# A change to a kernel

A Trainium2 kernel in raw Bass. Each change is traced through the code before it is run; then its result is given, and at the end why.

## The inputs

From the reference program:

~~~python
D_MODEL = 1024
BATCH = 1
SEQ = 512
DEPTH = 2
CHUNK = 64
MEM_LEN = 256
SGU_BLOCK = 128
A_GROUPS = 4
A_WIDTH = D_MODEL // 2
A_GROUP_DIM = A_WIDTH // A_GROUPS
POOL_WINDOWS = (2, 4, 8, 16)
B_WIDTH = D_MODEL // 2
B_GROUP_DIM = B_WIDTH // len(POOL_WINDOWS)
C_WIDTH = D_MODEL
CONV_K = 3
XATTN_HEADS = 4
XATTN_HEAD_DIM = D_MODEL // XATTN_HEADS
D_FF = ((8 * D_MODEL // 3 + 127) // 128) * 128
FFN_CONV_K = 3
LN_EPS = 1e-5
DEEPNORM_ALPHA = (2 * DEPTH) ** 0.25
DEEPNORM_BETA = (8 * DEPTH) ** -0.25
N_EVEN = (DEPTH + 1) // 2
N_ODD = DEPTH // 2
DEPTH_2 = 1
HEAD_DIM = 64
D_RWKV = 512
D_ATT = 512
D_MIX = D_RWKV + D_ATT
N_RWKV_HEADS = D_RWKV // HEAD_DIM
N_ATT_HEADS = D_ATT // HEAD_DIM
LORA_W = 64
LORA_A = 64
N_LEFT_CHUNKS = 8
BAND = (N_LEFT_CHUNKS + 1) * CHUNK
REL_CLIP = 128
N_REL = CHUNK + REL_CLIP
RMS_EPS = 1e-6
GN_EPS = 64e-5
D_SHIFT = 4 * D_RWKV + LORA_W + LORA_A
D_IN = D_SHIFT + 4 * D_ATT
_drawn_inputs = setup_inputs
def setup_inputs(seed=0):
    out = dict(first_inputs(seed))
    for name, value in second_inputs(seed + 1).items():
        if name != "x":
            out[name + "_2"] = value
    return out
def setup_inputs(seed=0):
    import zlib
    import numpy as np
    out = dict(_drawn_inputs(seed))
    spreads = {}
    factors = {'sgu_ln_g': 7.416,
     'sgu_ln_b': 8.0,
     'sgu_b': 2.964,
     'ffn_conv_b': 8.0,
     'b_ada_2': 4.616,
     'w2_2': 5.457,
     'k_k_2': 39.01,
     'k_a_2': 6.187,
     'lnx_g_2': 4.535,
     'lnx_b_2': 26.996,
     'q_norm_g_2': 8.0,
     'k_norm_g_2': 8.0,
     'rel_bias_2': 6.832}
    for name, (base, spread) in spreads.items():
        noise = np.random.default_rng([zlib.crc32(name.encode()), seed]).standard_normal(out[name].shape)
        drawn = base * np.exp(spread * noise) if base else spread * noise
        out[name] = jnp.asarray(drawn.astype(out[name].dtype))
    for name, factor in factors.items():
        out[name] = (out[name] * factor).astype(out[name].dtype)
    return out
~~~

## The kernel

This version passes the check below. Parts that the changes do not touch are left out, as marked.

~~~python
from contextlib import ExitStack
import concourse.bass as bass
from concourse import mybir
F = mybir.dt.float32
FR = mybir.dt.float32r
ALU = mybir.AluOpType
ACT = mybir.ActivationFunctionType
AX = mybir.AxisListType
P = 128
D = 1024
T = 512
DFF = 2816
ALPHA = 4.0 ** 0.25
NR = 4
NH = 5
# ... lines 16 to 27 left out
        self.sem, self.step, self.engine, self.latest = sem, step, engine, latest
        self.counted, self.values, self.n = counted, {}, 0
    def up(self, *names):
        self.n += self.step
        for name in names:
            self.values[name] = self.n
        self.latest[self.engine] = (self.sem, self.n)
        return self.sem, self.step
    def at(self, name):
        return self.sem, 1 if self.counted is None else self.counted[name]
class Banks:
# ... lines 39 to 47 left out
    def tile(self, name):
        return self.tiles[self.place[name]]
    def vacant(self, name):
        old = self.former[name]
        if old is None or self.counted is None:
            return []
        return [self.counted[old]]
    def empties(self, name, sig, *events):
        got = sig.up(*events)
        self.values[name] = (sig.sem, sig.n)
        return got
def build(nc, I, out):
    with ExitStack() as ctx:
        def sb(name, shape, dt=F):
            return ctx.enter_context(nc.sbuf_tensor(name, shape, dt))
        XR = sb("XR", [P, 4, D])
        RAW = [sb(f"RAW{i}", [P, 2, 512]) for i in range(NR)]
        GB = sb("GB", [P, 2048])
# ... lines 66 to 70 left out
        SCR = sb("SCR", [P, 3136])
        CST = sb("CST", [P, 144])
        VEC = sb("VEC", [P, 384])
        SM = sb("SM", [P, 256])
        with ExitStack() as operands:
            XH, XL = [operands.enter_context(nc.sbuf_tensor(name, [P, 8, T], FR)) for name in ("XH", "XL")]
# ... lines 77 to 95 left out
        for engines in (None, nc):
            latest, sigs = {}, {}
            def sig(name, engine, step=1):
                if name not in sigs:
                    sigs[name] = Sig(semaphore(name), step, engine, latest, counted and counted[0][name])
# ... lines 101 to 115 left out
def programs(nc, I, out, sig, ps, latest, XR, XH, XL, RAW, WH, WL, VH, VL, MH, ML, GB, BIG, BIGR, LATE, LATER, LAST, SCR, SCRR, CST,
             VEC, SM, d_x, d_g, d_b, d_rel, d_sum, d_tok):
    ident = CST[:, 0:128]
    invc = CST[:, 128:144]
    nhalf = SM[:, 0:32]
    stats = SM[:, 64:112].rearrange("p (t j s) -> p t j s", t=4, j=2)
    mv = SM[:, 112:120].rearrange("p (t s) -> p t s", s=2)
    vr, rs = SM[:, 120:124], SM[:, 124:128]
# ... lines 124 to 139 left out
        at, got = 0, []
# ... lines 141 to 144 left out
    def w_block(stage, w, c0, n=512, rows=1024):
# ... lines 146 to 148 left out
    def w_columns(stage, w, c0, n, wide=128):
# ... lines 150 to 215 left out
            w_values(1, 0)
        w_fast(l)
    for name, c0, n in (("k", 512, 512), ("w", 2048, 128), ("r", 0, 512), ("v", 1024, 512), ("aq", 2176, 512),
                        ("ak", 2688, 512), ("g", 1536, 512), ("av", 3200, 512), ("ag", 3712, 512)):
        (w_block if name in ("k", "aq", "ak", "av") else w_columns)(("in2", name), I["w_in_2"][0], c0, n)
    for b in range(2):
        w_block(("out2", b), I["w_out_2"][0], 512 * b)
# ... lines 223 to 229 stand in the diff
        return RAW[raw_of[i]]
    def halves_of(i):
        return WH[half_of[i]], WL[half_of[i]]
    def columns(x, n=128):
        return x[:, :, :].rearrange("p a (b n) -> p (a b) n", n=n)
    w_in = [sig(f"w_in{i}", "dma", 16) for i in range(NR)]
    w_hi, w_lo = sig("w_hi", "A"), sig("w_lo", "V")
    gemm, turn = sig("gemm", "PE"), sig("turn", "PE")
    x_hi, x_lo = sig("x_hi", "A"), sig("x_lo", "V")
# ... lines 239 to 244 left out
    kv_out = sig("kv_out", "A")
    start_v = sig("start_v", "V")
    ln_v, ln_g = sig("ln_v", "V"), sig("ln_g", "G")
    mix_pe, mix_a, mix_v, mix_g = sig("mix_pe", "PE"), sig("mix_a", "A"), sig("mix_v", "V"), sig("mix_g", "G")
    xa_pe, xa_a, xa_v = sig("xa_pe", "PE"), sig("xa_a", "A"), sig("xa_v", "V")
    ffn_a, ffn_v = sig("ffn_a", "A"), sig("ffn_v", "V")
    ada_pe, ada_v, ada_g = sig("ada_pe", "PE"), sig("ada_v", "V"), sig("ada_g", "G")
    c_a = sig("c_act", "A")
    sum_in = {name: [sig(f"sum_{name}{g}", "dma", 16) for g in range(2)] for name in ("t1", "t2", "t3", "t4")}
    tok_out, tok_in = sig("tok_out", "dma", 16), [sig(f"tok_in{i}", "dma", 16) for i in range(3)]
    dn_a = sig("dn_a", "A")
    made = {"hi": 0, "lo": 0, "w": 0}
    def hi_to(e, n):
        while made["hi"] < min(n, n_chunks):
            i = made["hi"]
            w = chunks[i][1]
            e.wait_ge(*w_in[raw_of[i]].at(i))
            if before(half_of, i) is not None:
                e.wait_ge(*gemm.at(("used", before(half_of, i))))
            if half_of[i] > 2 and i >= n_out2:
                e.wait_ge(*x_lo.at(("y2", 7)))
            e.activation(halves_of(i)[0][:, :, 0:w], raw(i)[:, :, 0:w], ACT.Copy).then_inc(*w_hi.up(i))
            made["hi"] += 1
    def lo_to(e, n):
        while made["lo"] < min(n, n_chunks):
            i = made["lo"]
            w = chunks[i][1]
            wh, wl = halves_of(i)
            e.wait_ge(*w_hi.at(i))
            e.tensor_tensor(wl[:, :, 0:w], raw(i)[:, :, 0:w], wh[:, :, 0:w].bitcast(F),
                            ALU.subtract).then_inc(*w_lo.up(i))
            made["lo"] += 1
# ... lines 277 to 295 left out
        return e.matmul(o, ll, rh, start=False, stop=stop)
    def xa_x(kt, t):
        return XH[:, kt, 128 * t:128 * t + 128], XL[:, kt, 128 * t:128 * t + 128]
    def gemm_t(e, stage, nm, ntok=T, side=None, ready=None, order=(0, 1, 2, 3)):
        i0 = first[stage]
        bs = [ps.take((stage, m)) for m in range(nm)]
        for c in range(4):
# ... lines 303 to 308 stand in the diff
                        e.wait_ge(*w)
# ... lines 310 to 316 stand in the diff
                    if kt == 7:
                        r.then_inc(*gemm.up((stage, m), *[("used", i)] * (m == nm - 1)))
                    elif m == nm - 1 and k == 1:
                        r.then_inc(*gemm.up(("used", i)))
                if side and m == 1:
                    side()
            if side:
                side()
        ps.back(*[(stage, m) for m in order[:nm]])
    def gemm_c(e, stage, nm, side=None, per=2, each=iter(())):
        for m in range(nm):
            i = first[stage] + m
            wh, wl = [columns(w) for w in halves_of(i)]
            b = ps.take((stage, m))
            e.wait_ge(*w_lo.at(i))
            for w in ps.vacant((stage, m)):
                e.wait_ge(*w)
            for kt in range(8):
                r = mm3(e, b[:, :], wh[:, kt, :], wl[:, kt, :], XH[:, kt, :], XL[:, kt, :], kt == 0, kt == 7)
                if kt == 7:
                    r.then_inc(*gemm.up((stage, m), ("used", i)))
                next(each, None)
                if side and (kt + 1) % (8 // per) == 0:
                    side()
            ps.back((stage, m))
    def keys_pe(e, l, *parts, ready=None):
        for n in parts:
            i = first["kvk", l, n]
            wh, wl = [columns(w) for w in halves_of(i)]
            b = ps.take(("kvk", l, n))
            e.wait_ge(*w_lo.at(i))
            for w in ps.vacant(("kvk", l, n)):
                e.wait_ge(*w)
            for kt in range(8):
                if ready:
                    e.wait_ge(*ready(kt))
                r = mm3(e, b[:, 0:256], wh[:, kt, :], wl[:, kt, :], MH[:, kt, :], ML[:, kt, :], kt == 0, kt == 7)
            r.then_inc(*gemm.up(("kvk", l, n), ("used", i)))
            ps.back(("kvk", l, n))
    def values_pe(e, l, n):
        bs = [ps.take(("kvv", l, n, t)) for t in range(2)]
        for c in range(2):
            i = first["kvv", l, n] + c
            wh, wl = [columns(w, 256) for w in halves_of(i)]
            e.wait_ge(*w_lo.at(i))
            for t in range(2):
                if c == 0:
                    for w in ps.vacant(("kvv", l, n, t)):
                        e.wait_ge(*w)
                ts = slice(128 * t, 128 * t + 128)
                for k in range(4):
                    kt = 4 * c + k
                    r = mm3(e, bs[t][:, 0:256], MH[:, kt, ts], ML[:, kt, ts], wh[:, k, :], wl[:, k, :], kt == 0, kt == 7)
                if c:
                    r.then_inc(*gemm.up(("kvv", l, n, t), *[("used", i)] * t))
                elif t:
                    r.then_inc(*gemm.up(("used", i)))
        ps.back(("kvv", l, n, 0), ("kvv", l, n, 1))
    def keys_act(e, l, *parts):
        for n in parts:
            hi_to(e, first["kvk", l, n] + 1)
            e.wait_ge(*gemm.at(("kvk", l, n)))
            e.activation(KT[:, n, :], ps.tile(("kvk", l, n))[:, 0:256], ACT.Copy).then_inc(
                *ps.empties(("kvk", l, n), kv_out, ("k", l, n)))
    def values_act(e, l, n):
        hi_to(e, first["kvv", l, n] + 2)
        for t in range(2):
            e.wait_ge(*gemm.at(("kvv", l, n, t)))
            e.activation(VT[:, t, 256 * n:256 * n + 256], ps.tile(("kvv", l, n, t))[:, 0:256], ACT.Copy).then_inc(
                *ps.empties(("kvv", l, n, t), kv_out, ("v", l, n, t)))
    def gemm_late(e, stage, nm, turned, order=(0, 1, 2, 3), fill=None):
        i0 = first[stage]
        bs = [ps.take((stage, m)) for m in range(nm)]
        for half in range(2):
            if half and fill:
                fill()
            e.wait_ge(*x_lo.at((turned, 2 * half + 1, 1)))
            cs = slice(256 * half, 256 * half + 256)
            for c in range(4):
                i = i0 + c
                wh, wl = halves_of(i)
                if half == 0:
                    e.wait_ge(*w_lo.at(i))
                for m in range(nm):
# ... lines 401 to 403 left out
                    for k in range(2):
                        kt = 2 * c + k
                        ms = slice(128 * m, 128 * m + 128)
                        r = mm3(e, bs[m][:, cs], wh[:, k, ms], wl[:, k, ms], XH[:, kt, cs], XL[:, kt, cs],
                                kt == 0, kt == 7)
                        if half and kt == 7:
                            r.then_inc(*gemm.up((stage, m), *[("used", i)] * (m == nm - 1)))
                        elif half and m == nm - 1 and k == 1:
                            r.then_inc(*gemm.up(("used", i)))
                if half == 0 and c in (0, 2):
                    t = 2 + c // 2
                    e.wait_ge(*ln_v.at((turned, t)))
                    turn_pe(e, turned, t)
        ps.back(*[(stage, m) for m in order])
    def gemm_n(e, stage, xs, nc4, nt=4, final=None, ready=None, side=None):
        i0 = first[stage]
        bs = [ps.take((stage, t)) for t in range(nt)]
        cut = nc4 - 4 if final else nc4
        def part(c, t):
            i = i0 + c
            wh, wl = halves_of(i)
# ... lines 425 to 429 left out
            for k in range(2):
                kt = 2 * c + k
                if ready and t == 0:
                    e.wait_ge(*ready(kt))
                xh, xl = xs(kt, t)
                r = mm3(e, bs[t][:, :], xh, xl, wh[:, k, :], wl[:, k, :], kt == 0, kt == 2 * nc4 - 1)
            if c == nc4 - 1:
                r.then_inc(*gemm.up((stage, t), *[("used", i)] * (t == nt - 1)))
            elif t == nt - 1:
                r.then_inc(*gemm.up(("used", i)))
# ... lines 440 to 463 left out
    def turn_act(e, n, t, hi=XH, halves=(0, 1)):
        for q in halves:
            e.wait_ge(*turn.at((n, t, q)))
            e.activation(hi[:, 4 * q:4 * q + 4, 128 * t:128 * t + 128], k4(ps.tile((n, t, q))[:, :]),
                         ACT.Copy).then_inc(*x_hi.up((n, t, q)))
    def turn_dve(e, n, t, hi=XH, lo=XL, halves=(0, 1)):
        for q in halves:
            e.wait_ge(*x_hi.at((n, t, q)))
            e.tensor_tensor(lo[:, 4 * q:4 * q + 4, 128 * t:128 * t + 128], k4(ps.tile((n, t, q))[:, :]),
                            hi[:, 4 * q:4 * q + 4, 128 * t:128 * t + 128].bitcast(F),
                            ALU.subtract).then_inc(*ps.empties((n, t, q), x_lo, (n, t, q)))
# ... lines 475 to 485 left out
        keys_pe(e, 0, 0, ready=lambda kt: x_lo.at(("mem", 1, kt // 4)))
# ... lines 487 to 520 left out
        e.activation(ca, cc, ACT.Tanh, scale=0.5).then_inc(*c_a.up("tanh"))
# ... lines 522 to 541 left out
        e.tensor_scalar(ca, ca, 0.5, 0.5, ALU.mult, ALU.add).then_inc(*start_v.up("half"))
# ... lines 543 to 550 left out
        at = {
            "fcw0": I["ffn_conv_w"][0].rearrange("k (m c) -> (k m) c", c=P),
            "fcw1": I["ffn_conv_w"][1].rearrange("k (m c) -> (k m) c", c=P),
            "ccw": I["c_conv_w"][0].rearrange("k (m c) -> (k m) c", c=P),
            "fcb0": wide(I["ffn_conv_b"][0:1]), "fcb1": wide(I["ffn_conv_b"][1:2]),
            "rk": I["r_k_2"][0].rearrange("(a b) c -> a (b c)", b=2),
# ... lines 557 to 912 left out
    def cross_act(e, l, turned):
# ... lines 914 to 931 left out
        def scores(h):
            i = h % 3
            for tp in range(2):
# ... lines 935 to 938 left out
                for t in (2 * tp, 2 * tp + 1):
                    r = e.activation(Pm[i][:, t, :], v[:, t % 2, :], ACT.Exp, scale=0.0625, bias=mx[:, i, t:t + 1],
                                     accum_out=sm[:, i, t:t + 1])
# ... lines 942 to 1031 left out
    mod = SM[:, 148:172]
# ... lines 1033 to 1179 left out
        e.tensor_tensor(hT[:, j, :], gc[i], ps.tile((("up", l, nb), i))[:, :], ALU.mult).then_inc(
            *ps.empties((("up", l, nb), i), ffn_v, ("h", l, j)))
# ... lines 1182 to 1202 left out
        e.tensor_tensor(a21, a21, a22, ALU.subtract).then_inc(*ffn_v.up(("s1", l, k)))
# ... lines 1204 to 1261 left out
    def item_hi(e, l, n):
# ... lines 1263 to 1265 left out
        elif name == "C":
            for a in range(2 * k, 2 * k + pair(k)):
                e.wait_ge(*x_lo.at(("item", l, ITEMS.index(("A", a)))))
        elif RINGED.index(n) < 8:
            e.wait_ge(*gemm.at((("up", l, 10), 3)))
        else:
            e.wait_ge(*gemm.at(("used", first["ffn", l] + item_last(RINGED[RINGED.index(n) - 8]))))
        if name == "A":
            e.wait_ge(*ffn_v.at(("s1", l, k)))
# ... lines 1275 to 1279 left out
        e.activation(item_view(n, item_home(l, n)[0]), item_from(n), ACT.Copy).then_inc(*x_hi.up(("item", l, n)))
    def item_lo(e, l, n):
        e.wait_ge(*x_hi.at(("item", l, n)))
        hi, lo = item_home(l, n)
        e.tensor_tensor(item_view(n, lo), item_from(n), item_view(n, hi).bitcast(F), ALU.subtract).then_inc(
# ... lines 1285 to 1326 left out
    def down_pe(e, l):
        n, i0 = ("ffn", l), first["ffn", l]
# ... lines 1329 to 1334 left out
        def ready(m):
            e.wait_ge(*x_lo.at(("item", l, m)))
        def product(key, m, at, i, k, start, stop):
            wh, wl = halves_of(i)
            xh, xl = operand(m, at)
            return mm3(e, ps.tile(key)[:, :], xh, xl, wh[:, k, :], wl[:, k, :], start, stop)
        for s, (name, k) in enumerate(ITEMS[0:22]):
            e.wait_ge(*w_lo.at(i0 + s))
# ... lines 1343 to 1357 left out
        def part(name, q, u):
            i, m, key = i0 + FAST.index((name, q)), ITEMS.index((name.upper(), q)), ("down", l, {"c": 2, "d": 3, "e": 4}[name], u)
            if u == 0:
                e.wait_ge(*w_lo.at(i))
                ready(m)
            if q == 0:
                ps.take(key)
                for w in ps.vacant(key):
# ... lines 1366 to 1369 left out
            names = [key] * (q == 5) + [("used", i)] * u
            if names:
                r.then_inc(*gemm.up(*names))
        def behind(t):
            if l == 0:
                e.wait_ge(*ln_v.at((n, t)))
# ... lines 1376 to 1391 left out
    def items_at(s):
        got = [s + 8] if s < 14 else []
        got += [ITEMS.index(("C", q)) for q, at in enumerate((2, 6, 10, 13, 16, 18)) if at == s]
        got += [ITEMS.index(("D", q)) for q, at in enumerate((14, 16, 17, 19, 22, 23)) if at == s]
        return got + [ITEMS.index(("E", q)) for q, at in enumerate((24, 26, 28, 29, 30, 31)) if at == s]
    def down_act(e, l):
        n, i0 = ("ffn", l), first["ffn", l]
        limit = n_in2 if l else n_chunks
# ... lines 1400 to 1404 left out
        for s in range(34):
            if s == 20:
                for u in range(2):
                    e.wait_ge(*gemm.at(("down", l, 1, u)))
                    e.activation(U[u], ps.tile(("down", l, 1, u))[:, :], ACT.Copy).then_inc(
                        *ps.empties(("down", l, 1, u), dn_a, ("u", l, u)))
            hi_to(e, min(i0 + s + 1 + NH, limit))
            for m in items_at(s):
                item_hi(e, l, m)
        if l == 0:
# ... lines 1415 to 1430 stand in the diff
        def x(t, j):
            return XR[:, t, 512 * j:512 * j + 512]
        def stats_of(t, j):
            e.bn_stats(stats[:, t, j, :], x(t, j)).then_inc(*ln_v.up((n, t, j, "stats")))
        def scaled(t, j, src):
            return e.scalar_tensor_tensor(out=x(t, j), in0=x(t, j), scalar=ALPHA, in1=src, op0=ALU.mult, op1=ALU.add)
        def add(p, t, j):
            key = ("down", l, p, t % 2)
            e.tensor_tensor(x(t, j), x(t, j), ps.tile(key)[:, :], ALU.add).then_inc(*ps.empties(key, ln_v, (n, t, j)))
            e.wait_ge(*ln_v.at((n, t, j)))
        def row(t):
            u = t % 2
            if t < 2:
                e.wait_ge(*gemm.at(("down", l, 3, u)))
                e.wait_ge(*ln_v.at((n, "x12", u)))
                add(3, t, 1)
                stats_of(t, 1)
            else:
                e.wait_ge(*gemm.at(("down", l, 4, u)))
                e.wait_ge(*ln_v.at((n, "x21", u)))
                add(4, t, 0)
                stats_of(t, 0)
        def row_g(t):
            norm_g_dve(e, XR[:, t, :], n, t, 2, GB[:, 0:1024], gb_in.at(n))
        def row_end(t):
            norm_b_dve(e, XR[:, t, :], n, t, GB[:, 1024:2048])
        for m in (4, 5, 6, 7):
            item_lo(e, l, m)
        for s in range(34):
            for u in range(2):
                if s == 20:
                    e.wait_ge(*dn_a.at(("u", l, u)))
                    scaled(u, 0, U[u]).then_inc(*ln_v.up((n, "x11", u)))
                if s == 21:
                    e.wait_ge(*gemm.at(("down", l, 6, u)))
                    e.wait_ge(*ln_v.at((n, "x11", u)))
                    e.tensor_tensor(U[u], U[u], ps.tile(("down", l, 6, u))[:, :], ALU.add).then_inc(
                        *ps.empties(("down", l, 6, u), ln_v, (n, "sum", u)))
                if s == 22:
                    e.wait_ge(*ln_v.at((n, "sum", u)))
                    e.wait_ge(*gemm.at(("down", l, 5, u)))
                    e.tensor_tensor(Y[u], ps.tile(("down", l, 5, u))[:, :], U[u], ALU.subtract).then_inc(
                        *ps.empties(("down", l, 5, u), ln_v, (n, "y", u)))
                if s == 23:
                    e.wait_ge(*ln_v.at((n, "y", u)))
                    scaled(u, 1, Y[u]).then_inc(*ln_v.up((n, "x12", u)))
                if s == 24:
                    e.wait_ge(*gemm.at(("down", l, 7, u)))
                    scaled(2 + u, 0, ps.tile(("down", l, 7, u))[:, :]).then_inc(*ln_v.up((n, "ax21", u)))
                if s == 25:
                    scaled(2 + u, 1, Y[u]).then_inc(*ln_v.up((n, "ax22", u)))
                if s == 26:
                    e.wait_ge(*ln_v.at((n, "ax22", u)))
                    e.tensor_tensor(x(2 + u, 1), x(2 + u, 1), ps.tile(("down", l, 7, u))[:, :], ALU.subtract).then_inc(
                        *ps.empties(("down", l, 7, u), ln_v, (n, "x22", u)))
                if s == 27:
                    e.wait_ge(*ln_v.at((n, "ax21", u)))
                    e.tensor_tensor(x(2 + u, 0), x(2 + u, 0), U[u], ALU.add).then_inc(*ln_v.up((n, "x21", u)))
# ... lines 1489 to 1492 left out
                if s == 29:
                    e.wait_ge(*ln_v.at((n, "x22", u)))
                    stats_of(2 + u, 1)
            lo_to(e, min(i0 + s + 1 + NH, limit))
            if s == 1:
                token_sums(e, l, 9)
            if s == 5:
# ... lines 1500 to 1520 stand in the diff
        lo_to(e, i0 + 36 + NH)
        row_end(0)
        row(1)
        row_g(1)
        turn_dve(e, n, 0)
        row_end(1)
        row(2)
        row_g(2)
        turn_dve(e, n, 1)
        lo_to(e, i0 + 37 + NH)
        row_end(2)
        row(3)
        row_g(3)
# ... lines 1534 to 1539 stand in the diff
    def square_act(e, t):
        e.wait_ge(*ln_v.at((("ffn", 1), t)))
        if t:
            e.wait_ge(*rms_a.at(("sq", t - 1)))
        e.activation(SCR[:, 0:1024], XR[:, t, :], ACT.Square, accum_out=ss[:, t:t + 1]).then_inc(*rms_a.up(("sq", t)))
# ... lines 1545 to 1550 stand in the diff
        e.wait_ge(*rms_g.at(("ms", t)))
        e.tensor_tensor(rq[:, t:t + 1], ss[:, t:t + 1], nhalf[:, 0:1], ALU.pow).then_inc(*rms_g.up(t))
    def early_pool(e):
        e.wait_ge(*gemm.at(("used", first["ffn", 1] + 3)))
        e.wait_ge(*x_lo.at(("item", 1, ITEMS.index(("D", 3)))))
        e.dma_start(w2a2[0:64, :], I["w2_2"][0]).then_inc(*early_in.up())
        e.dma_start(w2a2[64:128, :], I["a2_2"][0]).then_inc(*early_in.up())
        e.wait_ge(*rel_out.at("rel"))
# ... lines 1559 to 1561 left out
    B = [big(2048 * i, 2048) for i in range(6)]
    L = [late(2048 * i, 2048) for i in range(4)]
# ... lines 1564 to 1567 left out
    h_pe, h_a, h_v = sig("h_pe", "PE"), sig("h_a", "A"), sig("h_v", "V")
    p2_pe, p2_a, p2_v, p2_g = sig("p2_pe", "PE"), sig("p2_a", "A"), sig("p2_v", "V"), sig("p2_g", "G")
    at_pe, at_a, at_v, at_g = sig("at_pe", "PE"), sig("at_a", "A"), sig("at_v", "V"), sig("at_g", "G")
# ... lines 1571 to 1573 left out
    hs = [SCR[:, 512 * i:512 * i + 512] for i in range(4)]
    R, K, Vt = v4(B[4]), v4(B[5]), v4(L[0])
    GS = [SCR[:, 1536 + 512 * i:2048 + 512 * i] for i in range(3)]
# ... lines 1577 to 1579 left out
    exch = SCR[:, 2600:2728]
    def bias(h, at, to):
        return flat(VH[3 + h // 4])[:, 256 * (h % 4) + at:256 * (h % 4) + to]
    def h_rows_pe(e):
        e.wait_ge(*early_in.at("early"))
        for m in range(4):
            b = ps.take(("bias", m))
            for w in ps.vacant(("bias", m)):
                e.wait_ge(*w)
            e.matmul(b[:, :], exch, L[3][:, 512 * m:512 * m + 512], start=True, stop=True).then_inc(*p2_pe.up(("bias", m)))
# ... lines 1590 to 1604 stand in the diff
        e.activation(VH[3 + m // 2][:, m % 2, :], ps.tile(("bias", m))[:, :], ACT.Copy).then_inc(
            *ps.empties(("bias", m), p2_a, ("bias", m)))
    def bias_dve(e, m):
        e.wait_ge(*p2_pe.at(("bias", m)))
        e.tensor_copy(VH[3 + m // 2][:, m % 2, :], ps.tile(("bias", m))[:, :]).then_inc(
            *ps.empties(("bias", m), p2_v, ("bias", m)))
# ... lines 1611 to 1628 stand in the diff
            e.tensor_tensor(XL[:, k, :], hs[k % 4], XH[:, k, :].bitcast(F), ALU.subtract).then_inc(*x_lo.up(("h2", k)))
        e.wait_ge(*rel_out.at("rel"))
        e.wait_ge(*rms_v.at("s1"))
        e.wait_ge(*rms_a.at(("xn", 3)))
        for k in range(8):
            if k % 2 == 0:
                e.wait_ge(*h_pe.at(k))
                if k >= 4:
                    e.wait_ge(*x_lo.at(("h2", k - 4)))
                e.tensor_scalar(hs[k % 4], ps.tile(("h", k))[:, :], s1[:, k:k + 1], mod[:, k:k + 1], ALU.mult,
                                ALU.add).then_inc(*ps.empties(("h", k), h_v, k))
            if k:
                low(k - 1)
            if k in (2, 4):
                lo_to(e, n_in2 + 1 + k // 2)
        low(7)
    qTa, kTa = v4(B[4]), v4(L[3])
    xr = XR[:, :, :].rearrange("p a b -> p (a b)")
    PTa = [v4(xr[:, 2048 * i:2048 * i + 2048]) for i in range(2)]
    Sb = [(L[1] if i < 4 else GB)[:, 512 * (i % 4):512 * (i % 4) + 512] for i in range(8)]
    am, asum = SM[:, 132:140], SM[:, 140:148]
    sq = [[B[4][:, 512 * j:512 * j + 512] for j in range(2)], [L[3][:, 512 * j:512 * j + 512] for j in range(2)]]
    ssq = [SM[:, 220:252], SM[:, 96:128]]
    QK = ((qtok, qTa, "qg"), (ktok, kTa, "kg"))
    def halves(h):
        return slice(64 * (h % 2), 64 * (h % 2) + 64)
    def norm_qk_pe(e, i):
        for n in range(12):
            if 7 <= n < 11:
                t = n - 7
                b = ps.take(("qk", i, t))
                for w in ps.vacant(("qk", i, t)):
                    e.wait_ge(*w)
                e.wait_ge(*at_g.at(("n", i, t)))
                for m in range(4):
                    r = e.transpose(b[:, 128 * m:128 * m + 128], QK[i][0][t][:, 128 * m:128 * m + 128], ident)
# ... lines 1665 to 1668 left out
    def norm_qk_act(e, i):
        for n in range(12):
            if n < 4:
                if n >= 2:
                    e.wait_ge(*at_v.at(("sq", i, n - 2)))
# ... lines 1674 to 1677 left out
                e.wait_ge(*p2_a.at(("qkv", i, n)))
                e.activation(sq[i][n % 2], QK[i][0][n], ACT.Square).then_inc(*at_a.up(("sq", i, n)))
            if n == 4:
                e.wait_ge(*at_v.at(("ms", i)))
                e.activation(ssq[i], ssq[i], ACT.Sqrt).then_inc(*at_a.up(("rms", i)))
            yield
    def norm_qk_dve(e, i):
        x, dst, g = QK[i]
        for n in range(12):
            if n < 4:
                e.wait_ge(*at_a.at(("sq", i, n)))
                e.tensor_reduce(ssq[i][:, 8 * n:8 * n + 8], sq[i][n % 2].rearrange("p (h d) -> p h d", h=8), AX.X,
                                ALU.add).then_inc(*at_v.up(("sq", i, n)))
            if n == 3:
                e.wait_ge(*at_v.at(("sq", i, 3)))
                e.tensor_scalar(ssq[i], ssq[i], 1.0 / 64, 1e-6, ALU.mult, ALU.add).then_inc(*at_v.up(("ms", i)))
# ... lines 1694 to 1714 left out
    def att_turns(scores, normed, turned, values):
        ready = []
        for n in range(0, 38, 2):
            for j in ready:
                values(j)
            ready = []
# ... lines 1721 to 1735 left out
    def att_pe_run(e):
# ... lines 1737 to 1760 left out
        def values(j):
# ... lines 1762 to 1765 left out
            e.wait_ge(*p2_a.at(("qkv", 2, 3)))
# ... lines 1767 to 1773 left out
    def att_act_run(e):
        def scores(n):
            i = n % 8
            e.wait_ge(*at_v.at(("max", n)))
            for j, k in enumerate((n, n + 1)):
                s = Sb[k % 8][:, 0:128 * (att_of(k)[1] + 1)]
                e.activation(s, s, ACT.Exp, bias=am[:, i + j:i + j + 1],
                             accum_out=asum[:, i + j:i + j + 1]).then_inc(*at_a.up(("e", k)))
        def turned(k):
# ... lines 1783 to 1786 left out
            e.activation(PTa[h % 2][:, 0:q + 1, 128 * q:128 * q + 128],
                         ps.tile(("ap", k))[:, 0:128 * (q + 1)].rearrange("p (m n) -> p m n", n=128),
                         ACT.Copy).then_inc(*ps.empties(("ap", k), at_a, ("ap", k)))
        yield from att_turns(scores, nothing, turned, nothing)
    def att_dve_run(e):
        def scores(n):
            i = n % 8
            for k in (n, n + 1):
# ... lines 1795 to 1798 left out
                if k < 4:
                    e.wait_ge(*p2_g.at("bias"))
# ... lines 1801 to 1805 left out
                if lo:
                    e.tensor_scalar(s[:, 0:lo], b[:, 0:lo], 0.125, bias(h, 0, 1), ALU.mult, ALU.add).then_inc(*at_v.up())
                e.scalar_tensor_tensor(out=s[:, lo:nk], in0=b[:, lo:nk], scalar=0.125, in1=bias(h, 256 - (nk - lo), 256),
                                       op0=ALU.mult, op1=ALU.add).then_inc(*ps.empties(("as", k), at_v, ("s", k)))
            s2 = (GB if n % 8 >= 4 else L[1]).rearrange("p (k m) -> p k m", k=4)[:, n % 4:n % 4 + 2, 0:128 * (att_of(n)[1] + 1)]
# ... lines 1811 to 1820 left out
        def values(j):
            e.wait_ge(*at_pe.at(("av", j)))
            if j == 0:
                e.wait_ge(*nm_pe.at(0))
                e.tensor_copy(Y0[0], ps.tile(("av", 0))[:, :]).then_inc(*ps.empties(("av", 0), at_v, "pv"))
                return
            e.wait_ge(*p2_v.at(("ag", j)))
            e.scalar_tensor_tensor(out=sga[j], in0=sga[j], scalar=0.5, in1=ps.tile(("av", j))[:, :], op0=ALU.mult,
# ... lines 1829 to 1836 stand in the diff
    MU = {"r": 0, "k": 4, "v": 8, "g": 12, "w": 16}
    omu = SM[:, 64:81]
    HOME = {name: [x[:, m, :] for m in range(4)] for name, x in (("r", R), ("k", K), ("v", Vt))}
    HOME.update({"g": [GS[m % 2] for m in range(4)], "w": [wd]})
    BESIDE = ("r", "v", "aq", "ak", "g", "av", "ag")
    ROWS = ("aq", "ak", "av")
    PER = {"r": 2, "v": 2}
    QKV = {"aq": (0, qtok), "ak": (1, ktok), "av": (2, va)}
    def shift_act(e, name, m):
        j, key = MU[name] + m, (("in2", name), m)
        e.wait_ge(*p2_v.at("omu"))
# ... lines 1848 to 1850 left out
        e.activation(HOME[name][m], ps.tile(key)[:, :], ACT.Copy, scale=omu[:, j:j + 1]).then_inc(
            *p2_a.up(("shift", name, m)))
    def shift_dve(e, name, m):
        o, key = HOME[name][m][:, 1:512], (("in2", name), m)
        e.wait_ge(*p2_a.at(("shift", name, m)))
        e.scalar_tensor_tensor(out=o, in0=ps.tile(key)[:, 0:511], scalar=vec("mu", MU[name] + m), in1=o, op0=ALU.mult,
                               op1=ALU.add).then_inc(*ps.empties(key, p2_v, (name, m)))
# ... lines 1858 to 1867 left out
                next(r, None)
        return side
    def bank_before(name, c):
        if name not in ROWS and c:
            return name, c - 1
        n = BESIDE.index(name)
        if c == 0 and n and BESIDE[n - 1] not in ROWS:
# ... lines 1875 to 1881 stand in the diff
        next(run)
        for name in BESIDE:
            side = side_of(name, run, norm, late, closing)
            if name in ROWS:
                gemm_n(e, ("in2", name), xa_x, 4, side=side)
            else:
                gemm_c(e, ("in2", name), 4, side, PER.get(name, 4), sums)
    def silu_act(e, m):
        if m:
            e.wait_ge(*p2_v.at(("gated", m - 1)))
        e.wait_ge(*p2_v.at(("g", m)))
        e.activation(GS[2], GS[m % 2], ACT.Tanh, scale=0.5).then_inc(*p2_a.up(("g", m)))
    def silu_dve(e, m):
        e.wait_ge(*p2_a.at(("g", m)))
        e.scalar_tensor_tensor(out=GS[m % 2], in0=GS[2], scalar=1.0, in1=GS[m % 2], op0=ALU.add,
                               op1=ALU.mult).then_inc(*p2_v.up(("gated", m)))
# ... lines 1898 to 1900 left out
    def spill_g_sync(e, m):
        e.wait_ge(*p2_v.at(("gated", m)))
        e.dma_start(d_g[:, 512 * m:512 * m + 512], GS[m % 2]).then_inc(*spg.up(m))
    def bank_act(e, name, m):
        if name == "ag":
            e.wait_ge(*gemm.at((("in2", "ag"), m)))
            e.wait_ge(*st_pe.at(("y", 7)))
            e.activation(sga[m], ps.tile((("in2", "ag"), m))[:, :], ACT.Tanh, scale=0.5).then_inc(*p2_a.up(("ag", m)))
        else:
            shift_act(e, name, m)
    def bank_dve(e, name, m):
        if name == "ag":
            e.wait_ge(*p2_a.at(("ag", m)))
            e.scalar_tensor_tensor(out=sga[m], in0=sga[m], scalar=1.0, in1=ps.tile((("in2", "ag"), m))[:, :], op0=ALU.add,
                                   op1=ALU.mult).then_inc(*ps.empties((("in2", "ag"), m), p2_v, ("ag", m)))
            if m == 0:
                e.wait_ge(*at_v.at("pv"))
                e.wait_ge(*p2_v.at(("ag", 0)))
# ... lines 1919 to 1922 left out
    def row_act(e, name, t):
# ... lines 1924 to 1930 left out
        e.activation(dst[t], ps.tile(key)[:, :], ACT.Copy).then_inc(*ps.empties(key, p2_a, ("qkv", j, t)))
    def dense_act(e, run, norm, late, closing):
        hi_to(e, first["in2", "r"] + 1)
        for m in range(4):
            shift_act(e, "k", m)
        for m in range(4):
            e.wait_ge(*p2_v.at(("k", m)))
            e.activation(X0[:, m, :], K[:, m, :], ACT.Square, scale=kkv[:, m:m + 1]).then_inc(*pr_a.up(("k2", m)))
# ... lines 1939 to 1958 left out
    def dense_dve(e, run, norm, late, closing):
        e.tensor_scalar(omu, VEC[:, vcol["mu"]:vcol["mu"] + 17], -1.0, 1.0, ALU.mult, ALU.add).then_inc(*p2_v.up("omu"))
# ... lines 1961 to 2013 left out
    def prep_pool(e):
        e.wait_ge(*ln_v.at((("ffn", 1), 3)))
        e.dma_start(GB[:, 0:1312], I["cstb"]).then_inc(*cb_in.up("cb"))
        e.wait_ge(*ada_v.at(("mod", 5)))
# ... lines 2018 to 2031 left out
    def prep_pe(e):
# ... lines 2033 to 2045 left out
        e.wait_ge(*p2_a.at("wd"))
# ... lines 2047 to 2067 left out
    def prep_act(e):
# ... lines 2069 to 2074 left out
        for mp in range(2):
# ... lines 2076 to 2078 left out
            for m in (2 * mp, 2 * mp + 1):
                for half, dst in ((0, LW), (1, TA)):
                    e.wait_ge(*pr_pe.at(("lora", m, half)))
                    e.activation(dst[:, m, :], ps.tile(("lora", m, half))[:, :], ACT.Tanh, scale=0.5,
                                 bias=hv[:, 4 * half + m:4 * half + m + 1]).then_inc(
# ... lines 2084 to 2087 left out
        for m in range(4):
            e.wait_ge(*pr_a.at(("lora", m, 1)))
            e.activation(X0[:, m, :], TA[:, m, :], ACT.Identity, scale=hka[:, m:m + 1],
                         bias=oka[:, m:m + 1]).then_inc(*pr_a.up(("x0", m)))
# ... lines 2092 to 2189 left out
                e.tensor_tensor(B[2], B[5], B[2], ALU.mult).then_inc(*pr_v.up("kt"))
# ... lines 2191 to 2204 left out
    NV = [L[2][:, 0:512], L[2][:, 1024:1536], B[5][:, 0:512], B[5][:, 1024:1536]]
# ... lines 2206 to 2219 left out
    def b3(key, at=0, n=4):
# ... lines 2221 to 2235 left out
    def inverse_pe(e, t):
# ... lines 2237 to 2243 left out
        def masked(name, src):
            bs = [bank(name, par) for par in range(2)]
# ... lines 2246 to 2254 left out
        for n in range(turns):
# ... lines 2256 to 2258 left out
            if n == 1:
                bs = [bank("l", par) for par in range(2)]
# ... lines 2261 to 2270 left out
            if 2 <= n < 12 and n % 2 == 0:
                bs = [bank("ix", lv, g) for g in range(2)]
# ... lines 2273 to 2282 left out
            if 2 <= n < 12 and n % 2:
                bs = [bank("t", lv, g) for g in range(2)]
# ... lines 2285 to 2393 left out
    def state_pe(e, t):
# ... lines 2395 to 2400 left out
        for c in (2 * t, 2 * t + 1):
            pp, other = pps[c % 2], pps[1 - c % 2]
            bs = [bank(("w", par), c) for par in range(2)]
# ... lines 2404 to 2415 left out
            for h in (0, 4, 1, 5, 2, 6, 3, 7):
                hs = slice(64 * h, 64 * h + 64)
# ... lines 2418 to 2424 left out
            for m in range(4):
                for x, u, last in ((Kk[t % 2], Vk[:, t, :], False), (Bk[t % 2], Us[c % 2], True)):
                    for par in range(2):
                        hs = slice(128 * m + 64 * par, 128 * m + 64 * par + 64)
# ... lines 2429 to 2431 left out
            for h in (0, 4, 1, 5, 2, 6, 3, 7):
                hs = slice(64 * h, 64 * h + 64)
# ... lines 2434 to 2518 left out
                e.tensor_reduce(gs, NV[t].rearrange("p (h n) -> p h n", n=64), AX.X, ALU.add).then_inc(*nm_v.up(("sq", t)))
# ... lines 2520 to 2570 left out
    def closing_dve(e):
        e.wait_ge(*st_pe.at(("y", 7)))
        e.memset(ones, 1.0).then_inc(*o_v.up())
        for n in range(12):
# ... lines 2575 to 2578 left out
            ts, yT = slice(128 * t, 128 * t + 128), v4(NV[t])
# ... lines 2580 to 2596 left out
    def half_act(e, m):
        e.wait_ge(*at_v.at(("y", m)))
        e.activation(XH[:, 4 + m, :], sga[m], ACT.Copy).then_inc(*x_hi.up(("y2", 4 + m)))
    def half_dve(e, m):
        e.wait_ge(*x_hi.at(("y2", 4 + m)))
        e.tensor_tensor(XL[:, 4 + m, :], sga[m], XH[:, 4 + m, :].bitcast(F), ALU.subtract).then_inc(*x_lo.up(("y2", 4 + m)))
    def out_dma(e, t, j):
        cs = slice(512 * j, 512 * j + 512)
        e.wait_ge(*o_v.at((t, j)))
        e.dma_start(rows_out[:, t, cs], xs[t][:, cs]).then_inc(*stored.up((t, j)))
    def out_row_dve(e, t, j):
        key, cs = (("out2", j), t), slice(512 * j, 512 * j + 512)
# ... lines 2609 to 2613 left out
        e.tensor_tensor(x, ps.tile(key)[:, :], gate[:, cs], ALU.mult).then_inc(*ps.empties(key, o_v, (t, j, "gated")))
        e.wait_ge(*back_x.at("x"))
        e.wait_ge(*o_v.at((t, j, "gated")))
        e.tensor_tensor(xs[t][:, cs], xs[t][:, cs], x, ALU.add).then_inc(*o_v.up((t, j)))
# ... lines 2618 to 2696 left out
    def out_part_pe(e, t, c):
        b = ps.tile((("out2", 0), t)) if c else ps.take((("out2", 0), t))
        i = n_out2 + c
        wh, wl = halves_of(i)
        if c == 0:
            for w in ps.vacant((("out2", 0), t)):
                e.wait_ge(*w)
            e.wait_ge(*x_lo.at(("yr", t)))
        if c >= 2:
            e.wait_ge(*x_lo.at(("y2", 2 * c + 1)))
        if t == 0:
            e.wait_ge(*w_lo.at(i))
        for k in range(2):
            kt = 2 * c + k
            xh, xl = xa_x(kt, t)
            r = mm3(e, b[:, :], xh, xl, wh[:, k, :], wl[:, k, :], kt == 0, kt == 7)
        if c == 3:
            r.then_inc(*gemm.up((("out2", 0), t), *[("used", i)] * (t == 3)))
            ps.back((("out2", 0), t))
        elif t == 3:
            r.then_inc(*gemm.up(("used", i)))
# ... lines 2718 to 2731 left out
    def vector(e):
# ... lines 2733 to 2735 left out
        for l in range(2):
            if l:
                c_dve(e, ("ffn", 0))
# ... lines 2739 to 2745 left out
    def scalar(e):
# ... lines 2747 to 2749 left out
        for l in range(2):
            if l:
                c_act(e, ("ffn", 0))
# ... lines 2753 to 2759 left out
    def gpsimd(e):
# ... lines 2761 to 2763 left out
        for l in range(2):
            for name, after, g, b in (("mix", "xa", "ln_xa_g", "ln_xa_b"), ("xa", "ffn", "ln_ffn_g", "ln_ffn_b"),
                                      ("ffn", "mix", "ln_mix_g", "ln_mix_b")):
# ... lines 2767 to 2774 left out
                if name == "ffn":
                    if l == 0:
                        sums_pool(e, 0, 5)
                        sums_pool(e, 1, 0)
                    tokens_pool(e, l)
                    down_pool(e, l)
                if (name, l) == ("ffn", 1):
                    early_pool(e)
# ... lines 2783 to 2789 stand in the diff
                    load_gb(e, (after, k), I[g][k], I[b][k])
                if name == "mix":
                    sums_pool(e, l, 2 + l)
                if name == "xa" and l == 0:
                    sums_pool(e, l, 4)
        second_pool(e)
    def sync(e):
        ahead = NH + NR
# ... lines 2798 to 2802 left out
        for nb in range(1, 11):
            for c in range(4):
                for half in range(2):
# ... lines 2806 to 2810 left out
                    if half == 0:
# ... lines 2812 to 2825 left out
def constants():
# ... lines 2827 to 2832 left out
    def level(row, col, n):
        return (row // (2 * n) == col // (2 * n)) & (row // n % 2 == 1) & (col // n % 2 == 0)
# ... lines 2835 to 2867 left out
~~~

## The check

Each version is built for the chip and then run in the instruction-level simulator with its race detector on. The run must end, and the outputs must be finite and agree with the reference within bounds. A version can fail by a data race, a semaphore race, a deadlock, NaN or inf, wrong values, a read of memory that it has not written, or a refusal by the build. The simulator fills memory that was never written with NaN and refuses most reads of bytes that still belong to an earlier tile.

## Change 1, to the kernel above

~~~diff
--- before.py
+++ after.py
@@ -223,7 +223,7 @@
     n_chunks = len(chunks)
     n_in2, n_out2 = first["in2", "k"], first["out2", 0]
     raw_of = [i % NR for i in range(n_in2)] + [i % 3 for i in range(n_chunks - n_in2)]
-    half_of = [i % NH for i in range(n_in2)] + [i % 3 for i in range(n_out2 - n_in2)] + [0, 1, 2, 0, 1, 3, 4, 2]
+    half_of = [(i + 1) % NH for i in range(n_in2)] + [i % 3 for i in range(n_out2 - n_in2)] + [0, 1, 2, 0, 1, 3, 4, 2]
     def before(places, i):
         return max((j for j in range(i) if places[j] == places[i]), default=None)
     def raw(i):
@@ -303,6 +303,22 @@
             i = i0 + c
             wh, wl = halves_of(i)
             e.wait_ge(*w_lo.at(i))
+            if ready and c == 0:
+                for kt in range(2):
+                    e.wait_ge(*ready(x_hi, kt))
+                    for m in range(nm):
+                        ms = slice(128 * m, 128 * m + 128)
+                        if kt == 0:
+                            for w in ps.vacant((stage, m)):
+                                e.wait_ge(*w)
+                        e.matmul(bs[m][:, 0:ntok], wh[:, kt, ms], XH[:, kt, 0:ntok], start=kt == 0, stop=False)
+                        e.matmul(bs[m][:, 0:ntok], wl[:, kt, ms], XH[:, kt, 0:ntok], start=False, stop=False)
+                    e.wait_ge(*ready(x_lo, kt))
+                    for m in range(nm):
+                        r = e.matmul(bs[m][:, 0:ntok], wh[:, kt, 128 * m:128 * m + 128], XL[:, kt, 0:ntok], start=False,
+                                     stop=False)
+                r.then_inc(*gemm.up(("used", i)))
+                continue
             for m in range(nm):
                 if c == 0:
                     for w in ps.vacant((stage, m)):
@@ -310,7 +326,7 @@
                 for k in range(2):
                     kt = 2 * c + k
                     if ready and m == 0:
-                        e.wait_ge(*ready(kt))
+                        e.wait_ge(*ready(x_lo, kt))
                     ms = slice(128 * m, 128 * m + 128)
                     r = mm3(e, bs[m][:, 0:ntok], wh[:, k, ms], wl[:, k, ms], XH[:, kt, 0:ntok], XL[:, kt, 0:ntok],
                             kt == 0, kt == 7)
@@ -1415,16 +1431,17 @@
             hi_to(e, i0 + 36 + NH)
             rows_ln_act(e, n, i0 + 36)
             return
-        hi_to(e, n_in2)
+        hi_to(e, n_in2 + 1)
         for t in range(3):
             square_act(e, t)
+            if t == 2:
+                bias_act(e, 0)
             xn_act(e, t)
-        bias_act(e, 0)
-        bias_act(e, 1)
-        square_act(e, 3)
-        hi_to(e, n_in2 + 2)
-        xn_act(e, 3)
-        hi_to(e, n_in2 + 3)
+        bias_act(e, 2)
+        bias_act(e, 3)
+        for half in range(2):
+            square_last_act(e, half)
+        xn_last_act(e)
     def down_dve(e, l):
         n, i0 = ("ffn", l), first["ffn", l]
         limit = n_in2 if l else n_chunks
@@ -1500,21 +1517,20 @@
                 token_sums(e, l, 10)
             for m in items_at(s):
                 item_lo(e, l, m)
-        lo_to(e, i0 + 35 + NH)
+        lo_to(e, i0 + 35 + NH + l)
         if l:
             e.wait_ge(*ada_v.at(("mod", 5)))
             e.scalar_tensor_tensor(out=s1, in0=mod[:, 8:16], scalar=1.0, in1=VEC[:, vcol["ng"]:vcol["ng"] + 8],
                                    op0=ALU.add, op1=ALU.mult).then_inc(*rms_v.up("s1"))
-            for t in range(4):
+            for t in range(3):
                 row(t)
                 if t:
                     row_end(t - 1)
                 row_g(t)
-            bias_dve(e, 2)
-            row_end(3)
-            bias_dve(e, 3)
-            e.wait_ge(*rms_g.at(3))
-            lo_to(e, n_in2 + 1)
+            row(3)
+            row_end(2)
+            last_row_dve(e, n)
+            xn_last_dve(e)
             return
         row(0)
         row_g(0)
@@ -1534,6 +1550,20 @@
         lo_to(e, i0 + 38 + NH)
         row_end(3)
         lo_to(e, i0 + 39 + NH)
+    def last_row_dve(e, n):
+        x, g, b = XR[:, 3, :], GB[:, 0:1024], GB[:, 1024:2048]
+        e.wait_ge(*latest["V"])
+        e.bn_aggr(mv[:, 3, :], stats[:, 3, 0:2, :]).then_inc(*ln_v.up((n, 3, "aggr")))
+        bias_dve(e, 1)
+        e.wait_ge(*ln_v.at((n, 3, "aggr")))
+        e.scalar_tensor_tensor(out=x, in0=x, scalar=mv[:, 3, 0:1], in1=g, op0=ALU.subtract,
+                               op1=ALU.mult).then_inc(*ln_v.up((n, 3, "g")))
+        e.wait_ge(*ln_v.at((n, 3, "g")))
+        e.wait_ge(*ln_g.at((n, 3)))
+        for half in range(2):
+            cs = slice(512 * half, 512 * half + 512)
+            e.scalar_tensor_tensor(out=x[:, cs], in0=x[:, cs], scalar=rs[:, 3:4], in1=b[:, cs], op0=ALU.mult,
+                                   op1=ALU.add).then_inc(*ln_v.up((n, 3, half), (n, 3)))
     s1, ss, rq = SM[:, 172:180], SM[:, 180:184], SM[:, 184:188]
     xn = big(0, 4096, 4)
     rms_a, rms_v, rms_g = sig("rms_a", "A"), sig("rms_v", "V"), sig("rms_g", "G")
@@ -1545,6 +1575,27 @@
     def xn_act(e, t):
         e.wait_ge(*rms_g.at(t))
         e.activation(xn[:, t, :], XR[:, t, :], ACT.Copy, scale=rq[:, t:t + 1]).then_inc(*rms_a.up(("xn", t)))
+    sqa = SM[:, 252:253]
+    def square_last_act(e, half):
+        cs = slice(512 * half, 512 * half + 512)
+        e.wait_ge(*ln_v.at((("ffn", 1), 3, half)))
+        e.wait_ge(*latest["A"] if half else rms_a.at(("sq", 2)))
+        e.activation(SCR[:, cs], XR[:, 3, cs], ACT.Square, accum_out=ss[:, 3:4] if half else sqa).then_inc(
+            *rms_a.up(("sq", 3, half)))
+    def xn_last_act(e):
+        e.wait_ge(*rms_g.at(3))
+        e.activation(xn[:, 3, 0:256], XR[:, 3, 0:256], ACT.Copy, scale=rq[:, 3:4]).then_inc(*rms_a.up(("xn", 3)))
+    def xn_last_dve(e):
+        e.wait_ge(*rms_g.at(3))
+        e.tensor_scalar(xn[:, 3, 256:1024], XR[:, 3, 256:1024], rq[:, 3:4], None, ALU.mult).then_inc(*rms_v.up(("xn", 3)))
+    def rms_last_pool(e):
+        e.wait_ge(*rms_a.at(("sq", 3, 0)))
+        e.tensor_scalar(sqa, sqa, 1.0 / D, 1e-6, ALU.mult, ALU.add).then_inc(*rms_g.up("ms half"))
+        e.wait_ge(*rms_g.at("ms half"))
+        e.wait_ge(*rms_a.at(("sq", 3, 1)))
+        e.tensor_scalar(ss[:, 3:4], ss[:, 3:4], 1.0 / D, sqa, ALU.mult, ALU.add).then_inc(*rms_g.up(("ms", 3)))
+        e.wait_ge(*rms_g.at(("ms", 3)))
+        e.tensor_tensor(rq[:, 3:4], ss[:, 3:4], nhalf[:, 0:1], ALU.pow).then_inc(*rms_g.up(3))
     def rms_pool(e, t):
         e.wait_ge(*rms_a.at(("sq", t)))
         e.tensor_scalar(ss[:, t:t + 1], ss[:, t:t + 1], 1.0 / D, 1e-6, ALU.mult, ALU.add).then_inc(*rms_g.up(("ms", t)))
@@ -1590,15 +1641,18 @@
         ps.back(*[("bias", m) for m in range(4)])
         for k in range(8):
             ps.take(("h", k))
-        for t in range(4):
-            e.wait_ge(*rms_a.at(("xn", t)))
-            for k in range(8):
-                if t == 0:
-                    for w in ps.vacant(("h", k)):
-                        e.wait_ge(*w)
-                r = e.transpose(ps.tile(("h", k))[:, 128 * t:128 * t + 128], xn[:, t, 128 * k:128 * k + 128], ident)
-                if t == 3:
-                    r.then_inc(*h_pe.up(k))
+        for ks, ts in ((range(4), range(3)), (range(4, 8), range(3)), (range(8), (3,))):
+            for t in ts:
+                e.wait_ge(*rms_a.at(("xn", t)))
+                for k in ks:
+                    if t == 0:
+                        for w in ps.vacant(("h", k)):
+                            e.wait_ge(*w)
+                    if (t, k) == (3, 2):
+                        e.wait_ge(*rms_v.at(("xn", 3)))
+                    r = e.transpose(ps.tile(("h", k))[:, 128 * t:128 * t + 128], xn[:, t, 128 * k:128 * k + 128], ident)
+                    if t == 3:
+                        r.then_inc(*h_pe.up(k))
         ps.back(*[("h", k) for k in range(8)])
     def bias_act(e, m):
         e.wait_ge(*p2_pe.at(("bias", m)))
@@ -1611,18 +1665,19 @@
     def h_rows_act(e):
         e.dma_start(d_x, XR[:, :, :].rearrange("p a b -> p (a b)")).then_inc(*spx.up("x"))
         e.wait_ge(*rms_v.at("s1"))
+        def affine(k):
+            e.wait_ge(*h_pe.at(k))
+            if k >= 4:
+                e.wait_ge(*x_lo.at(("h2", k - 4)))
+            e.activation(hs[k % 4], ps.tile(("h", k))[:, :], ACT.Identity, scale=s1[:, k:k + 1],
+                         bias=mod[:, k:k + 1]).then_inc(*ps.empties(("h", k), h_a, k))
         for k in range(8):
-            h = hs[k % 4]
-            if k % 2:
-                e.wait_ge(*h_pe.at(k))
-                if k >= 4:
-                    e.wait_ge(*x_lo.at(("h2", k - 4)))
-                e.activation(h, ps.tile(("h", k))[:, :], ACT.Identity, scale=s1[:, k:k + 1], bias=mod[:, k:k + 1]).then_inc(
-                    *ps.empties(("h", k), h_a, k))
-                e.wait_ge(*h_a.at(k))
-            else:
-                e.wait_ge(*h_v.at(k))
-            e.activation(XH[:, k, :], h, ACT.Copy).then_inc(*x_hi.up(("h2", k)))
+            if k % 2 == 0:
+                affine(k + 1)
+            e.wait_ge(*(h_a if k % 2 else h_v).at(k))
+            e.activation(XH[:, k, :], hs[k % 4], ACT.Copy).then_inc(*x_hi.up(("h2", k)))
+            if k in (1, 3):
+                hi_to(e, n_in2 + 2 + k // 2)
     def h_rows_dve(e):
         def low(k):
             e.wait_ge(*x_hi.at(("h2", k)))
@@ -1829,8 +1884,8 @@
                                    op1=ALU.mult).then_inc(*ps.empties(("av", j), at_v, ("y", j)))
         yield from att_turns(scores, normed, nothing, values)
     def mask_pool(e):
-        e.wait_ge(*p2_a.at(("bias", 1)))
-        e.wait_ge(*p2_v.at(("bias", 3)))
+        e.wait_ge(*p2_v.at(("bias", 1)))
+        e.wait_ge(*p2_a.at(("bias", 3)))
         for i in range(2):
             e.memset(VH[3 + i][0:64, :, :].rearrange("p a (b k) -> p (a b) k", k=256)[:, :, 192:256],
                      -1e30).then_inc(*p2_g.up("bias"))
@@ -1875,7 +1930,7 @@
             return BESIDE[n - 1], 3
         return None
     def dense_pe(e, run, norm, late, closing):
-        gemm_t(e, ("in2", "k"), 4, ready=lambda kt: x_lo.at(("h2", kt)))
+        gemm_t(e, ("in2", "k"), 4, ready=lambda x, kt: x.at(("h2", kt)))
         gemm_c(e, ("in2", "w"), 1)
         sums = key_sums_pe(e)
         next(sums)
@@ -2783,7 +2838,7 @@
                 for t in range(4):
                     norm_pool(e, (name, l), t)
                     if (name, l) == ("ffn", 1):
-                        rms_pool(e, t)
+                        rms_pool(e, t) if t < 3 else rms_last_pool(e)
                 k = l + (after == "mix")
                 if k < 2:
                     e.wait_ge(*ln_v.at(((name, l), 3)))
~~~

### Trace

1. Hunks in order.
 - `half_of`: the ring for chunks below `n_in2` is rotated by one; `WH`/`WL` slots.
 - `gemm_t`: a separate c == 0 path when `ready` is given, and `ready` now takes a signal; banks `bs[m]`, `gemm` "used".
 - `down_act`: chunk `n_in2` is converted earlier; bias 0, 2, 3 on ACT; the last row is squared in halves.
 - `down_dve`: `lo_to` gains `+ l`; row 3 goes to `last_row_dve` and `xn_last_dve`.
 - New `last_row_dve`, `square_last_act`, `xn_last_act`, `xn_last_dve`, `rms_last_pool`, `sqa = SM[:, 252:253]`.
 - `h_rows_pe`: transposes regrouped. `h_rows_act`: affine one step ahead, with `hi_to` inside.
 - `mask_pool`, `dense_pe`, `gpsimd`: waits and calls renamed to match.

2. Ring rotation. Does any slot lose its reuse wait? `hi_to` waits `gemm.at(("used", before(half_of, i)))`, computed from the new list, and `lo_to` follows `w_hi`. Inside the ring every predecessor is still five back. At the border, chunk `n_in2` (slot 0) waits for the last chunk with (i+1) % 5 == 0. Slots 3 and 4 are taken by bias through `VH[3 + m // 2]`. Those copies wait `p2_pe` for a matmul issued by `h_rows_pe`, taken to follow the down matmuls (the call site is left out); matmuls complete in program order, as the Trainium skill's TensorE page states. The old contents are therefore consumed, whichever chunks sat there. Any prologue use of a fixed slot is left out.

3. Early chunk `n_in2`. The down stage has 22 item chunks plus 18 `FAST` parts, so `n_in2` = i0 + 40. `lo_to(i0 + 35 + NH + l)` is i0 + 41 = `n_in2 + 1` for l = 1, matching ACT's `hi_to(e, n_in2 + 1)`. Can ACT's "used" wait close a cycle? At worst it needs chunk i0 + 39. DVE makes its low half before reaching `n_in2`, since `lo_to` goes in order; all items are split by the end of the 34 trips, and the banks for partials 3 and 4 come from tiles emptied there. `row(0)` then follows. PE needs none of the rows to finish the down stage as far as printed. The sync load conditions are left out.

4. Last row on DVE. Order: row(2), row_end(1), row_g(2), row(3), row_end(2), `last_row_dve`. The wait on `latest["V"]` covers `stats_of(3, ...)`, as those increments are lower on the same `ln_v`. `bn_aggr` signals (n, 3, "aggr"); the first product waits it, and the second waits (n, 3, "g") and `ln_g.at((n, 3))`. Pool reaches `norm_pool(3)` after `rms_pool(2)`, which needs square 2, which needs row_end(2): already issued. The name that `norm_pool` waits on is left out. Value: (x − mean)·g, then ·rs + b, halves disjoint. The dropped `gb_in` wait was taken by earlier rows on this queue. The name (n, 3) is raised twice and keeps the second count, so `prep_pool` overwrites `GB` only after both halves.

5. RMS of row 3. Half 0 waits (n, 3, 0) and `sq 2` before `SCR[:, 0:512]`; half 1 waits `latest["A"]`, which is half 0's increment. `accum_out` goes to `sqa`, then `ss[:, 3:4]`. Column 252 sits just past `ssq[0]`, 220 to 252, and inside the 256 columns; no printed view covers it. Pool computes sqa/D + 1e-6, waits "ms half" and ("sq", 3, 1), then ss/D + sqa, waits, and takes the power. Epsilon is added once. The immediate and pointer pair has the shape that `att_dve_run` passes to `tensor_scalar` on DVE; on Pool it is the same operand form, in SBUF.

6. Split `xn`. ACT writes columns 0:256, DVE 256:1024. PE waits `rms_a` ("xn", 3) for t = 3 and, at k = 2, `rms_v` ("xn", 3); k = 0, 1 read 0:256 only. Is DVE's write to BIG ordered behind old readers? It waits `rms_g.at(3)`, which follows ACT's squares, which follow bias 2 and 3, which follow the down matmuls. ACT's own earlier reads precede in FIFO. It is ordered.

7. Transposes. First group k 0..3, t 0..2; then k 4..7, t 0..2; then t = 3 for all. Each k takes its vacancy wait at t = 0, once. If some h tiles take the down banks, they wait for row(3); if others take bias banks, for bias 0, 2, 3 on ACT and 1 on DVE. ACT runs sq2, bias 0, xn 2, bias 2, 3, then the halves; DVE runs bias 1 inside the last row, before it waits for `ln_g` 3. The bias matmuls precede every transpose on PE, so no bias copy waits on a transpose. No loop forms. `h_pe` still rises in k order, 1 to 8.

8. `h_rows_act`. k = 0: affine(1), wait `h_v(0)`, `XH[0]`. k = 1: `h_a(1)`, `XH[1]`, `hi_to(n_in2 + 2)`. k = 4: affine(5) waits low(1), which DVE issued at its k = 2. k = 6: affine(7) waits low(3), issued at DVE's k = 4, before `lo_to(n_in2 + 3)`, and that needs ACT's k = 3 `hi_to(n_in2 + 3)`, already past. At DVE's k = 2, `lo_to(n_in2 + 2)` needs ACT's k = 1 conversion. ACT's k = 2 needs `h_v(2)`, issued before that. No cycle. `hs` 0 and 1 overlay the square scratch; DVE waits ("xn", 3), behind both squares on `rms_a`, and ACT's affine(1) waits `h_pe(1)`, behind the same.

9. `gemm_t`, c = 0. kt = 0: `x_hi` 0, four vacancies, hi·hi with start, lo·hi; then `x_lo` 0, hi·lo. kt = 1 repeats without start. Each bank gets one clearing start, and groups lie in separate banks. The "used" increment sits on the final matmul, after all reads of the chunk, so slot 0 may be refilled by chunk `n_in2 + 3`; ACT and DVE do that only in the dense phase, with h rows finished. For c ≥ 1, `x_lo` implies `x_hi`. The stop comes at kt = 7 from `mm3`. The only printed `ready` caller passes the two-argument lambda; `keys_pe` has its own.

10. Mask. Pool waits `p2_v` bias 1 and `p2_a` bias 3; ACT issues bias 0, 2, 3 in FIFO on that counter, so the value covers all three. This closes both `VH` tiles. A hidden reader of the old names, such as ("bias", 1) on `p2_a`, cannot be judged.

11. Weighing. No printed line fails. The riskiest new access is DVE's share of `xn` row 3, read by PE from k = 2; `e.wait_ge(*rms_v.at(("xn", 3)))` closes it. Remaining doubt lies in left-out lines: sync loads, column 252, `norm_pool`. The forecast is that the version passes.

Verdict before the run: it passes the check (chance of passing: 82 in 100).

### Result

The version deadlocked.

~~~text
DeadlockException: Deadlock detected!
simulate(): machine quiescent with 19 timeline(s) still parked — deadlock:
  Core 0: DVE waits for an instruction of its own.
  Core 0: DVE is stuck at I-13696 (BNStats, kernel.py:1451): ln_v (Sem129) is 207 and must be >= 212. DVE I-1
~~~

## Trying a fix

The message parks DVE at a `BNStats` with `ln_v` (Sem129) at 207 and 212 required; it is cut after "DVE I-1". In `row(3)`, `add(4, 3, 0)` raises `(n, 3, 0)` and then waits for that name before `stats_of(3, 0)`. The changed `last_row_dve` raises `(n, 3, half)` on the same signal, so half 0 reuses the name, and `values` keeps the later count. From 207 at the add, the increments are stats 208, `row_end(2)` likely 209 (its body is left out), aggregation 210, product 211, half 0 212. DVE thus waits for its own later instruction. A repair can give the halves names that no add uses, in the raise and in the wait of `square_last_act`. Renaming there leaves `add`, shared by all rows, alone. Half 1 takes the new form too; no other printed collision of this kind appears.

~~~diff
--- before.py
+++ after.py
@@ -1564,5 +1564,5 @@
             cs = slice(512 * half, 512 * half + 512)
             e.scalar_tensor_tensor(out=x[:, cs], in0=x[:, cs], scalar=rs[:, 3:4], in1=b[:, cs], op0=ALU.mult,
-                                   op1=ALU.add).then_inc(*ln_v.up((n, 3, half), (n, 3)))
+                                   op1=ALU.add).then_inc(*ln_v.up((n, 3, "half", half), (n, 3)))
     s1, ss, rq = SM[:, 172:180], SM[:, 180:184], SM[:, 184:188]
     xn = big(0, 4096, 4)
@@ -1579,5 +1579,5 @@
     def square_last_act(e, half):
         cs = slice(512 * half, 512 * half + 512)
-        e.wait_ge(*ln_v.at((("ffn", 1), 3, half)))
+        e.wait_ge(*ln_v.at((("ffn", 1), 3, "half", half)))
         e.wait_ge(*latest["A"] if half else rms_a.at(("sq", 2)))
         e.activation(SCR[:, cs], XR[:, 3, cs], ACT.Square, accum_out=ss[:, 3:4] if half else sqa).then_inc(
~~~

The wait in `add` resolves to the add's own count, 207, and `square_last_act` still waits for each finished half under its new name. No increment, semaphore or byte of memory is added, so every other count stays. The deadlock may have hidden faults in later code never reached: column 252, the split `xn` row, or the wait inside the left-out `norm_pool`. These are the main remaining risk; a pass is more likely than not. Chance of passing: 77 in 100.

The patched version passed the check.

The pass confirms that the reused name was the fault and that the later code holds no second fault that this check finds; the patched version was not run on a chip. The patch cures the fault: ACT still waits for each half, and no order is added or overlap given up. Renaming the event in `add`, in its raise and its wait, should serve too, provided that no left-out line waits for an add under the old name; it was not run. The two hunks were tested only together.

## Why change 1 failed

The deciding rule is in `Sig`: `up` does `self.values[name] = self.n`, so a repeated name keeps its last count. The program is generated twice, and `at` returns the count kept from the first pass, even to a wait generated before the last raise.

Before the change, the printed code raised each add's name on `ln_v` once, so the wait in `add` asked for an increment already issued.

A chip would hang too: an in-order VectorE queue cannot pass a wait on its own later increment, and the Trainium skill's hang page lists unsatisfiable semaphore waits as a cause.

The trace in hindsight. Step 4 went wrong. It listed `row(3)` as one item and did not expand it into `add(4, 3, 0)`, whose raise and wait use the same key as half 0. It even stated that `(n, 3)`, raised twice, "keeps the second count", yet did not apply that rule to `(n, 3, 0)`.

The printed lines showed it: `ps.empties(key, ln_v, (n, t, j))`, the wait after it, `add(4, t, 0)` for rows 2 and 3, the new `ln_v.up((n, 3, half), (n, 3))`, and the overwrite in `up`.

Step 5 wrote the key out, (n, 3, 0), without comparing it with the add's; what it says of the scalar engine's wait is true, since the kept count is half 0's. Step 7's "DVE runs bias 1 inside the last row" is never reached, because row 3 blocks first. Step 11's "No printed line fails" is false, and its remaining doubt was put in left-out lines while the fault stood in printed ones.

The recount of i0 + 41 in step 3 and the `hi_to` and `lo_to` order in step 8 hold. The patched version, which changes names alone, passes.

To carry over. Where increments are looked up by name and a repeated name keeps its last count, compare every new event key, with real indices, against the keys the same semaphore already carries, expanding helpers. A wait on the repeated key, placed between the two raises on the raising engine, never returns.
